# A change to a kernel

A Trainium2 kernel in raw Bass. Each change is traced through the code before it is run; then its result is given, and at the end why.

## The inputs

From the reference program:

~~~python
D_MODEL = 1024
BATCH = 1
SEQ = 2048
DEPTH = 1
CHUNK = 64
Q_BLOCK = 128
EPS = 1e-6
MLA_HEADS = 8
MLA_NOPE = 64
MLA_ROPE = 32
MLA_V = 64
MLA_QK = MLA_NOPE + MLA_ROPE
Q_LORA = 768
KV_LORA = 256
ROPE_THETA = 10000.0
MLA_WIDTH = MLA_HEADS * MLA_V
HG_HEADS = 8
HG_DK = 64
HG_DV = 64
HG_KEY_WIDTH = HG_HEADS * HG_DK
HG_WIDTH = HG_HEADS * HG_DV
HG_BLOCK = 32
N_BRANCH = 2
IN_SPLITS = (Q_LORA, KV_LORA, MLA_ROPE, MLA_WIDTH,
             HG_KEY_WIDTH, HG_KEY_WIDTH, HG_WIDTH, HG_WIDTH,
             N_BRANCH * D_MODEL)
D_IN = sum(IN_SPLITS)
kernel_name = "hybrid_mla_hgrn2_gated_merge"
_drawn_inputs = setup_inputs
def setup_inputs(seed: int = 0) -> dict:
    key = jax.random.key(seed)
    ks = jax.random.split(key, 14)
    def nrm(k, shape, fan_in):
        return jax.random.normal(k, shape, jnp.float32) * (fan_in ** -0.5)
    def gain(k, shape):
        return 1.0 + 0.02 * jax.random.normal(k, shape, jnp.float32)
    return {
        "x": jax.random.normal(ks[0], (BATCH, SEQ, D_MODEL), jnp.float32),
        "g_pre": gain(ks[1], (DEPTH, D_MODEL)),
        "w_in": nrm(ks[2], (DEPTH, D_MODEL, D_IN), D_MODEL),
        "b_gate": 0.01 * jax.random.normal(ks[3], (DEPTH, N_BRANCH * D_MODEL), jnp.float32),
        "g_q": gain(ks[4], (DEPTH, Q_LORA)),
        "w_uq": nrm(ks[5], (DEPTH, Q_LORA, MLA_HEADS * MLA_QK), Q_LORA),
        "g_kv": gain(ks[6], (DEPTH, KV_LORA)),
        "w_ukv": nrm(ks[7], (DEPTH, KV_LORA, MLA_HEADS * (MLA_NOPE + MLA_V)), KV_LORA),
        "lb_logits": 0.1 * jax.random.normal(ks[8], (DEPTH + 1, HG_KEY_WIDTH), jnp.float32),
        "g_hgrn": gain(ks[9], (DEPTH, HG_DV)),
        "w_branch_a": nrm(ks[10], (DEPTH, MLA_WIDTH, D_MODEL), MLA_WIDTH),
        "w_branch_b": nrm(ks[11], (DEPTH, HG_WIDTH, D_MODEL), HG_WIDTH),
        "w_out": nrm(ks[12], (DEPTH, D_MODEL, D_MODEL), D_MODEL),
        "g_post": gain(ks[13], (DEPTH, D_MODEL)),
    }
def setup_inputs(seed=0):
    import zlib
    import numpy as np
    out = dict(_drawn_inputs(seed))
    spreads = {}
    factors = {'b_gate': 8.0, 'g_q': 8.0, 'g_kv': 8.0, 'g_hgrn': 3.768, 'g_post': 3.88}
    for name, (base, spread) in spreads.items():
        noise = np.random.default_rng([zlib.crc32(name.encode()), seed]).standard_normal(out[name].shape)
        drawn = base * np.exp(spread * noise) if base else spread * noise
        out[name] = __import__('jax').numpy.asarray(drawn.astype(out[name].dtype))
    for name, factor in factors.items():
        out[name] = (out[name] * factor).astype(out[name].dtype)
    return out
~~~

## The kernel

This version passes the check below. Parts that the changes do not touch are left out, as marked.

~~~python
import numpy as np
import concourse.bass as bass
from concourse import mybir
from contextlib import ExitStack
from collections import namedtuple
F32 = mybir.dt.float32
F32R = mybir.dt.float32r
ALU = mybir.AluOpType
ACT = mybir.ActivationFunctionType
AX = mybir.AxisListType
ds = bass.ds
P = 128
S = 2048
D = 1024
KD = D // P
TT = S // P
BLK = 512
NB = S // BLK
TPB = BLK // P
EPS = 1e-6
HEADS = 8
NOPE, ROPE, VD = 64, 32, 64
QK = NOPE + ROPE
Q_LORA, KV_LORA = 768, 256
KQ, KKV = Q_LORA // P, KV_LORA // P
# ... lines 26 to 29 left out
HG_BLOCK = 64
HG_MID = HG_BLOCK // 2
PAIRS = HEADS // 2
NCH = S // HG_BLOCK
W = HEADS * VD
# ... lines 35 to 43 left out
N_LORA = KQ + KKV
# ... lines 45 to 48 left out
N_FM = T_ML + 2 * KD
# ... lines 50 to 65 left out
KH = KD // 2
FW, TW = P, W // 2
# ... lines 68 to 79 left out
def input_projection(nc, plain_hi, plain_lo, sums_hi, sums_lo, shared, early, x, g_pre, w_in, b_gate, lb_logits, g_hgrn, ident_d, causal_d,
                     projT, gateTok, hgTok, rsRow, rsTok):
    SEQ = projection_units()
# ... lines 83 to 118 left out
    with ExitStack() as ctx:
        def sb(name, shape, dt=F32):
            return ctx.enter_context(nc.sbuf_tensor(name, shape, dt))
        def sem(name):
            sems.append(nc.alloc_semaphore(name))
            return sems[-1]
        with nc.sbuf_tensor("t_raw", [P, KD, W], F32) as t_raw, nc.sbuf_tensor("t_hi", [P, 2, KH, TW], F32R) as t_hi, \
                nc.sbuf_tensor("t_lo", [P, 2, KH, TW], F32R) as t_lo:
            pass
        with nc.sbuf_tensor("c_room", [P, 14, BLK], F32), nc.sbuf_tensor("c_sum_hi", [P, BLK], F32R) as c_sum_hi, \
                nc.sbuf_tensor("c_sum_lo", [P, BLK], F32R) as c_sum_lo:
            pass
        x_tile = sb("x_tile", [P, 2, TPB, D])
        with nc.sbuf_tensor("t_first", [P, 2, TPB * TW], F32) as t_first:
            pass
        with nc.sbuf_tensor("c_squares", [P, 2, 2, BLK], F32) as c_squares:
# ... lines 135 to 137 left out
        with nc.sbuf_tensor("t_second", [P, 2, TPB * TW], F32) as t_second:
            pass
        outs = sb("outs", [P, 4, BLK])
        gain = sb("gain", [P, KD])
# ... lines 142 to 159 left out
        ident = shared.ident
# ... lines 161 to 180 left out
        w_hi_ready = sem("w_hi_ready")
        w_ready = sem("w_ready")
        prod_done = sem("prod_done")
# ... lines 184 to 192 left out
        next_in = sem("next_in")
# ... lines 194 to 225 left out
        def slot_free(u, i):
# ... lines 227 to 237 left out
            of = {("F", "P"): (4, 5, 6, 3), ("F", "F"): (4, 5, 6, 3), ("T", "T"): (4, 5, 6, 3), ("T", "F"): (3, 3, 6, 6),
# ... lines 239 to 318 left out
        with nc.Block() as block:
            @block.sync
            def _(sp):
# ... lines 322 to 347 left out
                def load_next_constants():
                    sp.dma_start(shared.causal[:], causal_d).then_inc(next_const, 16)
                    sp.dma_start(shared.bias, b_gate.rearrange("o (k p) -> p (o k)", p=P),
                                 allow_slow_non_contiguous=True).then_inc(next_const, 16)
                    for row in range(2):
                        sp.dma_start(shared.lb_in[:, row], lb_logits[row:row + 1].rearrange("o (h p) -> p (o h)", p=P),
                                     allow_slow_non_contiguous=True).then_inc(next_const, 16)
                    sp.dma_start(shared.gain[:], g_hgrn[0:1, :].to_broadcast([P, VD])).then_inc(next_const, 16)
                def place(u, half, second):
                    p, of, n = SEQ[u]
# ... lines 358 to 368 left out
                for j in range(TPB):
                    load_x(0, j)
                    if j == 1:
                        sp.dma_start(ident[:], ident_d).then_inc(const_in, 16)
                        sp.dma_start(gain[:], g_pre.rearrange("o (k p) -> p (o k)", p=P),
                                     allow_slow_non_contiguous=True).then_inc(const_in, 16)
# ... lines 375 to 432 left out
            def _(pool):
# ... lines 434 to 437 left out
                def first_sums(u):
                    (b11, b12), (b21, b22) = raw_blocks(u)
                    n, room = 4 * sums_before(u), sum_room(u)
# ... lines 441 to 708 left out
            def _(dve):
# ... lines 710 to 732 left out
                def lo_of_operand(m):
                    u = UNIT_OF[m]
                    dve.wait_ge(w_hi_ready, m + 1)
                    if kind(u) == "R":
                        dve.tensor_tensor(rope_w[:, :, ROPE:2 * ROPE], rope_raw[:], rope_w[:, :, 0:ROPE].bitcast(F32), ALU.subtract)\
                           .then_inc(w_ready, 1)
# ... lines 739 to 742 left out
                    dve.tensor_tensor(slot_lo(u, i), operand(u, i), slot_hi(u, i).bitcast(F32), ALU.subtract).then_inc(w_ready, 1)
# ... lines 744 to 761 left out
                def combine(m):
# ... lines 763 to 767 left out
                    if kind(u) == "P":
                        if i in (1, 3):
                            dve.wait_ge(prod_done, m + 1)
# ... lines 771 to 784 left out
                    if i in (U2_AT, U3_AT, C22_AT, C21_AT, C12_AT):
                        dve.wait_ge(prod_done, m + 1)
# ... lines 787 to 872 left out
                dve.wait_ge(next_in, 80)
            @block.tensor
            def _(pe):
# ... lines 876 to 914 left out
                def plain_product(u, i):
                    p, half, second = SEQ[u][0], i // 2, i % 2
                    pe.wait_ge(w_ready, OB[u] + 2 * second + 2)
# ... lines 918 to 925 left out
                    last.then_inc(prod_done, 1)
                def product(u, i):
                    pe.wait_ge(w_ready, OB[u] + i + 1)
# ... lines 929 to 949 left out
                    last.then_inc(prod_done, 1)
# ... lines 951 to 961 left out
                def rope_products(u):
                    p = SEQ[u][0]
                    pe.wait_ge(w_ready, OB[u] + 1)
# ... lines 965 to 970 left out
                    last.then_inc(prod_done, 1)
# ... lines 972 to 994 left out
                pe.transpose(bank[0:2 * TT, 6, 0:P], c_rstd[:], ident[:]).then_inc(c_row_turned, 1)
    clear_semaphores(nc, sems)
class Shared:
    def __init__(self, nc, ctx):
        def sb(name, shape, dt=F32):
            return ctx.enter_context(nc.sbuf_tensor("shared_" + name, shape, dt))
# ... lines 1001 to 1003 left out
        self.ident = sb("ident", [P, P])
        self.causal = sb("causal", [P, P], mybir.dt.int32)
        self.gain = sb("gain", [P, VD])
        small = sb("small", [P, P // 2])
        self.bias = small[:, 0:2 * KD]
        self.lb_in = small[:, 16:16 + 2 * PAIRS].rearrange("p (r h) -> p r h", r=2)
        self.lb_tmp = small[:, 24:24 + 3 * PAIRS].rearrange("p (r h) -> p r h", r=3)
        self.lb = small[:, 36:36 + PAIRS]
        self.span = small[:, 40:40 + PAIRS]
        self.kv_gain = small[:, 44:44 + KKV]
        self.kv_weights = self.w_raw[:].rearrange("p u k n -> p u (k n)")
        self.v_raw0 = sb("v_raw0", [P, D])
        self.kv_latents = self.v_raw0[:].rearrange("p (t n) -> p t n", n=BLK)
        self.ket = self.w_hi[:, 0].rearrange("p (u k) n -> p u (k n)", u=2)
class Early:
    def __init__(self, nc, ctx):
        def sb(name, shape, dt=F32):
            return ctx.enter_context(nc.sbuf_tensor("early_" + name, shape, dt))
# ... lines 1022 to 1034 left out
class Recurrence:
    def __init__(self, nc, ctx):
        CPB = BLK // HG_BLOCK
        def sb(name, shape, dt=F32):
            return ctx.enter_context(nc.sbuf_tensor("d_" + name, shape, dt))
# ... lines 1040 to 1052 left out
        self.o_sum = sb("o_sum", [P, 2, TPB, VD])
        self.inside = sb("inside", [P, BLK], mybir.dt.bfloat16)
        self.v_raw = sb("v_raw", [P, TPB, 2 * VD])
        self.v = sb("v", [P, TPB, 2, 2 * VD], F32R)
        self.mean = sb("mean", [P, 2 * TPB])
# ... lines 1058 to 1066 stand in the diff
            return ctx.enter_context(nc.sbuf_tensor("small_" + name, shape, dt))
        self.ident = sb("ident", [P, P])
        self.fold = sb("fold", [P, VD])
        self.early_q = sb("early_q", [P, P], F32R)
        self.late_k = sb("late_k", [P, P], F32R)
        self.mask_raw = sb("mask_raw", [P, 2, P])
        self.chunk_min = sb("chunk_min", [P, 2, NB])
        self.least = sb("least", [P, 2])
# ... lines 1075 to 1081 stand in the diff
    CPT = P // HG_BLOCK
    FIRST_PLACES = 8, 11, 11, 14, 15, (16, 16)
    PLACES = 0, 1, 1, 8, 9, (11, 12)
    HALVES = (slice(0, 64), slice(64, P))
    sems = []
    with ExitStack() as ctx:
        def sem(name):
            sems.append(nc.alloc_semaphore("d_" + name))
            return sems[-1]
        w_raw = [early.w_raw, shared.w_raw[:, 1]]
        w_hi = [early.w_hi, shared.w_hi[:, 1]]
        w_lo = [early.w_lo, shared.w_lo[:, 1]]
        q_in2, f_in2 = early.q_in, early.f_in
        v_raw = [early.v_raw, own.v_raw[:]]
        v = [early.v, own.v]
        ket = shared.ket
# ... lines 1098 to 1103 left out
        ident, causal, bias, gain, lb, span = shared.ident, shared.causal, shared.bias, shared.gain, shared.lb, shared.span
# ... lines 1105 to 1114 left out
        prod_done = sem("prod_done")
# ... lines 1116 to 1161 left out
        next_in = sem("next_in")
# ... lines 1163 to 1169 left out
        with nc.Block() as block:
            @block.sync
            def _(sp):
# ... lines 1173 to 1204 left out
                for arrived in qf_in:
                    sp.sem_inc(arrived, 32)
                for blk in range(NB):
                    unit(0, blk, blk)
# ... lines 1209 to 1214 stand in the diff
                sp.wait_ge(w_split, UNITS)
                sp.dma_start(shared.kv_weights, w_ukv.rearrange("(k p) n -> p k n", p=P)).then_inc(next_in, 16)
# ... lines 1217 to 1223 stand in the diff
                pool.memset(eps[:], EPS).then_inc(const_set, 1)
                pool.memset(masked[:], 0.0).then_inc(const_set, 1)
                pool.memset(decay[:], 0.0).then_inc(const_set, 1)
                pool.memset(states[:], 0.0).then_inc(const_set, 1)
# ... lines 1228 to 1251 left out
            def _(act):
                def logits(n, j):
                    act.wait_ge(prod_done, n * NJ + (j + 1))
# ... lines 1255 to 1262 left out
                def log_f(pair, n, u, trips):
# ... lines 1264 to 1268 left out
                    act.activation(e[:], f_in2[:, u], ACT.Ln, scale=span[:, ds(pair, 1)], bias=lb[:, ds(pair, 1)]).then_inc(ln_ready, 1)
# ... lines 1270 to 1272 left out
                def factors(n):
# ... lines 1274 to 1278 left out
                    act.activation(e[:], cum[:], ACT.Exp, scale=-1.0).then_inc(down_ready, 1)
                def round_unit(n, u):
# ... lines 1281 to 1283 left out
                    act.activation(ki[:, 0], e[:], ACT.Copy).then_inc(ki_hi, 1)
# ... lines 1285 to 1287 left out
                    act.activation(qd[:, 0], q_in2[:, u], ACT.Copy).then_inc(qd_hi, 1)
                def round_weights(n, u):
                    act.wait_ge(w_arrived[u], n * 8 + (16 - 8 * u))
                    if not is_first(n - 1):
                        act.wait_ge(prod_done, n * NJ - NJ)
                    act.activation(w_hi[u], w_raw[u], ACT.Copy).then_inc(w_hi_done, 1)
                def inverse_rms(n):
                    act.wait_ge(mean_ready, n + 1)
                    act.activation(logm[:], mean[:], ACT.Ln, bias=eps[:, 0:1], scale=1.0 / VD).then_inc(log_ready, 1)
                    act.wait_ge(log_ready, n + 1)
                    act.activation(rms[:], logm[:], ACT.Exp, scale=-0.5).then_inc(rms_ready, 1)
                def unit(pair, blk, n, more):
                    u = blk % 2
                    act.wait_ge(ket_turned, n + 1)
                    act.activation(ket[:, 0], bank[:, B_TURN[0]], ACT.Copy).then_inc(ket_hi, 1)
# ... lines 1303 to 1305 left out
                    for hh in range(2):
                        act.wait_ge(masked_ready, n * 2 + (hh + 1))
                        act.activation(a_hl[:, hh, 0], masked[:, hh], ACT.Copy).then_inc(a_hi, 1)
                    act.wait_ge(carried, n + 1)
                    for c in range(CPT):
                        act.wait_ge(updated, n * CPT + (c + 1))
                        act.activation(chunk_c(HALVES[1], c),
                                       bank[HALVES[1], B_UPD + c].rearrange("p (t h v) -> p t h v", h=2, v=VD)[:, :, 1],
                                       ACT.Copy).then_inc(upd_act, 1)
# ... lines 1315 to 1318 left out
                    act.activation(s_hl[:, :, 0], states[:, :, 1:CPB + 1].rearrange("p v c -> p c v"), ACT.Copy).then_inc(s_hi, 1)
# ... lines 1320 to 1322 left out
                    for hh in range(2):
                        act.wait_ge(o_done, n * 2 + (hh + 1))
                        act.activation(o_fm[:, hh], bank[:, B_SCORE + hh], ACT.Copy).then_inc(o_fm_ready, 1)
# ... lines 1326 to 1347 left out
            def _(dve):
# ... lines 1349 to 1377 left out
                def scaled_by_gain(n):
                    dve.wait_ge(normed, n + 1)
                    dve.wait_ge(o_stored, n * 16 + 16)
                    dve.tensor_tensor(o_out[:].rearrange("p t h n -> p h t n"), o_sum[:],
                                      gain[:].unsqueeze(1).unsqueeze(1).to_broadcast([P, 2, TPB, VD]), ALU.mult).then_inc(o_ready, 1)
# ... lines 1383 to 1439 left out
                dve.tensor_scalar(gain[:], gain[:], -1.0, None, ALU.mult).then_inc(inside_set, 1)
# ... lines 1441 to 1455 left out
            def _(pe):
# ... lines 1457 to 1493 left out
                def from_states(n):
                    pe.wait_ge(s_lo, n + 1)
                    for c in range(CPB):
                        own = slice(c * HG_BLOCK, (c + 1) * HG_BLOCK)
# ... lines 1498 to 1527 left out
                def unit(n, u, places):
                    for g in range(NJ * KD):
# ... lines 1530 to 1535 left out
                        last = three_products(pe, bank[:, j], (w_hi[u][:, k], w_lo[u][:, k]),
                                              (hT_hi[:, j, k], hT_lo[:, j, k]), k == 0, k == KD - 1)
                        if k == KD - 1:
                            last.then_inc(prod_done, 1)
# ... lines 1540 to 1545 left out
    kept = [o_stored] + stored
    clear_semaphores(nc, [x for x in sems if x not in kept])
    def outputs_stored(engine):
        engine.wait_ge(o_stored, 16 + 16 * UNITS)
        for x in stored:
# ... lines 1551 to 1557 stand in the diff
    E_LAST = E_END - Q_EV
    ROWS_BESIDE = {(1, NB - 1, i): rows for i, rows in enumerate(((0, 1), (2, 3), (4, 5), (6,), (7,), (8,)))}
    RING, OUTS, TURNED = 6, 4, 5
# ... lines 1561 to 1567 stand in the diff
    TILES = (tuple(range(KQ, N_LORA)), tuple(range(KQ)))
    N_WKV, N_WQ = 2 * KKV, 3 * KQ
    sems = []
    with ExitStack() as ctx:
        def sb(name, shape, dt=F32):
            return ctx.enter_context(nc.sbuf_tensor("b_" + name, shape, dt))
# ... lines 1574 to 1580 stand in the diff
        wk_lo = sb("wk_lo", [P, KKV, W], F32R)
        wv_hi = sb("wv_hi", [P, KKV, W], F32R)
        wv_lo = sb("wv_lo", [P, KKV, W], F32R)
        out = sb("out", [P, OUTS, 2, BLK], F32R)
        turned = sb("turned", [P, TURNED, BLK])
# ... lines 1586 to 1588 left out
        c_hi, c_lo = [], []
        for u in range(2):
            c_hi.append(sb(f"c_hi{u}", [P, N_LORA, BLK], F32R))
            c_lo.append(sb(f"c_lo{u}", [P, N_LORA, BLK], F32R))
        wq_hi = sb("wq_hi", [P, KQ, X_END], F32R)
        wq_lo = sb("wq_lo", [P, KQ, X_END], F32R)
        k_x = sb("k_x", [NB * HALF_ROPE, 2, BLK])
        k_cs = sb("k_cs", [NB * HALF_ROPE, 2, BLK])
        k_t = sb("k_t", [NB * HALF_ROPE, 2, BLK])
# ... lines 1598 to 1609 stand in the diff
        cs_in = sem("cs_in")
        k_in = sem("k_in")
        c_hi_ready = sem("c_hi_ready")
        c_ready = [sem("ckv_ready"), sem("cq_ready")]
        cs_ready = sem("cs_ready")
        prod_done = sem("prod_done")
# ... lines 1616 to 1629 left out
        def products_of(g, blk):
            return number(g, blk, EVICTIONS[g] - 1) + 1
        def bank_of(e):
            return e % RING if e < E_LAST else (0, 1, 6, 7)[(e - E_LAST) % 4]
        def turn_use(g, blk, i):
            return TURN_USES.index((g, blk, i))
# ... lines 1636 to 1672 stand in the diff
        PREPARED = [(KV, 0, 0), (KV, 0, 1)] + [job[1:] for e in NUMBERS for job in BESIDE.get(e, ()) if job[0] == "c"]
        PREPARED_AT = {c: n for n, c in enumerate(PREPARED)}
        def banks_read(pe):
            pe.wait_ge(const_in, 32)
            pe.wait_ge(turned_ready, turn_use(Q, NB - 1, Q_EV - 1) + 1)
        def sync(sp, attend):
            def load_c(blk, g):
                first, end = TILES[g][0], TILES[g][-1] + 1
                sp.dma_start(c_lo[blk % 2][:, first:end].bitcast(F32),
                             projT[first:end, :, block_cols(blk)].rearrange("k p n -> p k n")).then_inc(c_in[blk % 2][g], 16)
                load_rs(blk, g)
            def load_rs(blk, g):
                sp.dma_start(rs[:, g, blk % 2], rsRow[g:g + 1, block_cols(blk)].to_broadcast([P, BLK])).then_inc(rs_in[blk % 2][g], 16)
            def load_c_again(blk, g):
                sp.wait_ge(prod_done, products_of(g, blk - 2))
# ... lines 1688 to 1690 left out
            def store(g, blk, i):
                e, cols = number(g, blk, i), block_cols(blk)
                if g == KV and i >= V_AT:
# ... lines 1694 to 1696 left out
                for part in range(2):
                    src = out[:, e % OUTS, part].bitcast(F32)
                    if g == KV and i < V_AT:
                        dma = sp.dma_start(knT[i, part, :, cols], src)
                    elif g == KV:
                        dma = sp.dma_start(vTok[blk * TPB + i - V_AT, :, part * BLK:(part + 1) * BLK], src)
                    elif i < X_AT:
                        dma = sp.dma_start(qnT[i, part, :, cols], src)
                    else:
                        dma = sp.dma_start(qpT[part, i - X_AT, :, cols], src)
                    dma.then_inc(stored[e % OUTS], 16)
            def stored_up_to(n):
# ... lines 1709 to 1727 stand in the diff
                    store(g, blk, i)
                    if (g, blk, i) == (Q, 3, 0):
                        sp.wait_ge(w_ready, len(W_PARTS))
                        sp.wait_ge(prod_done, products_of(KV, NB - 1))
# ... lines 1732 to 1734 left out
        def gpsimd(pool, attend):
            def load_cs(blk):
                for part, row in ((0, NOPE), (1, QK + HALF_ROPE)):
                    for h in range(HEADS):
                        pool.dma_start(cos_sin[h * HALF_ROPE:(h + 1) * HALF_ROPE, part],
                                     rope_d[row:row + HALF_ROPE, block_cols(blk)]).then_inc(cs_in, 16)
            def load_k():
                for blk in range(NB):
                    to, cols = slice(blk * HALF_ROPE, (blk + 1) * HALF_ROPE), block_cols(blk)
                    for part, row in ((0, NOPE), (1, QK + HALF_ROPE)):
                        for low in range(2):
                            rows = slice(low * ROPE + part * HALF_ROPE, low * ROPE + (part + 1) * HALF_ROPE)
                            pool.dma_start((k_x, k_t)[low][to, part], projT[T_PE, rows, cols]).then_inc(k_in, 16)
                        pool.dma_start(k_cs[to, part], rope_d[row:row + HALF_ROPE, cols]).then_inc(k_in, 16)
            def store_k(y):
                pool.wait_ge(k_lo, y + 1)
                for blk in range(NB):
                    for part in range(2):
                        pool.dma_start(kpT[part, y * HALF_ROPE:(y + 1) * HALF_ROPE, block_cols(blk)],
                                     k_out[blk * HALF_ROPE:(blk + 1) * HALF_ROPE, part].bitcast(F32)).then_inc(k_stored, 16)
            def stored_up_to(n):
# ... lines 1756 to 1762 stand in the diff
            load_cs(1)
            store_k(1)
            pool.wait_ge(cs_ready, 4)
            load_cs(2)
            pool.wait_ge(w_ready, len(W_PARTS))
            pool.wait_ge(prod_done, products_of(KV, NB - 1))
# ... lines 1769 to 1772 left out
            for of in range(2):
                attend.load_first_queries(pool, of)
            pool.wait_ge(cs_ready, 6)
            load_cs(3)
            for of in range(2, NB):
                stored_up_to(number(Q, of, 0) + Q_EV)
                attend.load_first_queries(pool, of)
# ... lines 1780 to 1791 stand in the diff
            def evict(g, blk, i):
                e = number(g, blk, i)
                if e >= OUTS:
                    act.wait_ge(stored[e % OUTS], e // OUTS * 32)
                if g == KV and i >= V_AT:
                    t = blk * TPB + i - V_AT
                    act.wait_ge(const_in, 32)
                    act.wait_ge(prod_done, e + 1)
                    act.activation(out[:, e % OUTS].rearrange("p a (h c n) -> p (a h) c n", c=2, n=VD)[:, :, 0],
                                   per_head(bank[:, bank_of(e)], VD), ACT.Copy, scale=rstd[:, t:t + 1]).then_inc(v_hi, 1)
                else:
                    use = turn_use(g, blk, i)
                    act.wait_ge(turned_ready, use + 1)
                    act.activation(out[:, e % OUTS, 0], turned[:, use % TURNED], ACT.Copy).then_inc(out_hi, 1)
            def round_shared_key(y):
# ... lines 1807 to 1809 left out
                act.activation(k_out[:, 0], k_t[:, 0], ACT.Copy).then_inc(k_hi, 1)
            for m in range(KKV):
                round_weights(m)
                prepare(KV, 0, m)
            for m in range(KKV, N_WKV):
                round_weights(m)
            for g, blk in BLOCKS:
                for i in range(EVICTIONS[g]):
                    evict(g, blk, i)
                    for job in BESIDE.get((g, blk, i), ()):
# ... lines 1820 to 1827 stand in the diff
                    if (g, blk, i) in KEY_TURNS:
# ... lines 1829 to 1837 stand in the diff
                dve.wait_ge(c_hi_ready, n + 1)
                dve.tensor_tensor(c_lo[u][:, tile], raw_latents(g, blk, m), c_hi[u][:, tile].bitcast(F32), ALU.subtract)\
                   .then_inc(c_ready[g], 1)
            def scaled_table(blk):
                dve.wait_ge(cs_in, 16 * 2 * HEADS * (blk + 1))
# ... lines 1843 to 1848 left out
            def scale(g, blk, i):
                e, use = number(g, blk, i), turn_use(g, blk, i)
                dve.wait_ge(prod_done, e + 1)
# ... lines 1852 to 1865 left out
            def rotate(blk):
# ... lines 1867 to 1871 left out
                dve.wait_ge(prod_done, e1 + 1)
# ... lines 1873 to 1875 left out
                dve.wait_ge(prod_done, e2 + 1)
# ... lines 1877 to 1901 left out
            for g, blk in BLOCKS:
                for i in range(EVICTIONS[g]):
# ... lines 1904 to 1921 left out
                    for job in BESIDE.get((g, blk, i), ()):
                        if job[0] == "c":
                            prepare(*job[1:])
                        else:
                            split_weights(N_WKV + job[1])
                    for y, (of, at, _) in enumerate(KEY_TURNS):
                        if (g, blk) == (of, at) and i in (0, 2):
                            (turn_shared_key, split_shared_key)[i // 2](y)
        def tensor(pe, attend):
            def bank_read(e):
                g, blk, i = NUMBERS[e]
                if g == KV and i >= V_AT:
                    pe.wait_ge(v_lo, blk * TPB + i - V_AT + 1)
                elif i < X_AT:
                    pe.wait_ge(turned_ready, turn_use(g, blk, i) + 1)
                else:
                    pe.wait_ge(cross_ready, blk * 4 + 2 * (i - X_AT + 1))
            for g, blk in BLOCKS:
# ... lines 1940 to 1948 stand in the diff
                    if users:
                        bank_read(users[-1])
                    dst, depth = bank[:, bank_of(e)], len(TILES[g])
# ... lines 1952 to 1957 stand in the diff
                        if g == KV and i < V_AT:
                            a, b = (wk_hi[:, k, of], wk_lo[:, k, of]), (c_hi[u][:, tile], c_lo[u][:, tile])
                        elif g == KV:
                            a, b = (c_hi[u][:, tile, of], c_lo[u][:, tile, of]), (wv_hi[:, k], wv_lo[:, k])
                        else:
                            a, b = (wq_hi[:, k, of], wq_lo[:, k, of]), (c_hi[u][:, tile], c_lo[u][:, tile])
                        last = three_products(pe, dst, a, b, k == 0, k == depth - 1)
                    last.then_inc(prod_done, 1)
                    if (g, blk, i) == (Q, NB - 1, 0):
                        pe.wait_ge(turned_ready, turn_use(Q, NB - 2, X_AT - 1) + 1)
# ... lines 1968 to 1989 left out
def attention(nc, small, latent, qnT, qpT, knT, kpT, vTok, ident_d, oA):
# ... lines 1991 to 1994 left out
    TILE_AT, TILES = {}, 0
# ... lines 1996 to 2028 left out
    with ExitStack() as ctx:
        def sb(name, shape, dt=F32):
            return ctx.enter_context(nc.sbuf_tensor(name, shape, dt))
        def sem(name):
            sems.append(nc.alloc_semaphore("c_" + name))
            return sems[-1]
# ... lines 2035 to 2044 left out
        ident, fold, early_q, late_k, mask_raw = small.ident, small.fold, small.early_q, small.late_k, small.mask_raw
# ... lines 2046 to 2074 left out
        def load_first_keys(sp):
            for half in range(2):
                sp.dma_start(fold[half * VD:(half + 1) * VD, :], ident_d[0:VD, 0:VD]).then_inc(const_in, 16)
            for part in range(2):
                sp.dma_start(k_sb[0][0:NOPE, part].bitcast(F32), knT[0, part, 0:NOPE]).then_inc(first_k, 16)
        def load_first_values(sp):
            sp.dma_start(v_sb[0][:].bitcast(F32), vTok[:, :, 0:P].rearrange("t p n -> p t n")).then_inc(first_v, 16)
        def load_first_shared_key(sp):
            for part in range(2):
                sp.dma_start(k_sb[0][PE_ROWS, part].bitcast(F32), kpT[part]).then_inc(first_k, 16)
        def load_first_queries(sp, blk):
            cols = slice(blk * BLK, (blk + 1) * BLK)
            for part in range(2):
                sp.dma_start(q_sb[0][0:NOPE, part, cols].bitcast(F32), qnT[0, part, 0:NOPE, cols]).then_inc(first_q[blk], 16)
                for y in range(2):
                    sp.dma_start(q_sb[0][NOPE + y * (ROPE // 2):NOPE + (y + 1) * (ROPE // 2), part, cols].bitcast(F32),
                                 qpT[part, y, 0:ROPE // 2, cols]).then_inc(first_q[blk], 16)
# ... lines 2092 to 2148 left out
        def scores_done(engine):
            engine.wait_ge(qk_done, HEADS * CHUNKS)
        def scores_read(engine):
            engine.wait_ge(exp_done, HEADS * PIECES + 1)
        def tiles_read(engine):
            engine.wait_ge(pv_done, HEADS * TILES + 1 + RING)
        def banks_read(engine):
            engine.wait_ge(turn_read, HEADS * TURNS + 1)
            engine.wait_ge(o_copied, HEADS * NB + 1)
# ... lines 2158 to 2172 left out
        def sync(sp, output):
            for part in range(2):
                sp.dma_start(k_sb[1][PE_ROWS, part].bitcast(F32), kpT[part]).then_inc(head_in[1], 16)
            def load_head(i, u):
                for part in range(2):
# ... lines 2178 to 2180 left out
                    for y in range(2):
                        sp.dma_start(q_sb[u][NOPE + y * (ROPE // 2):NOPE + (y + 1) * (ROPE // 2), part].bitcast(F32),
                                     qpT[part, y, ds(i * ROPE + u * (ROPE // 2), ROPE // 2), :]).then_inc(head_in[u], 16)
# ... lines 2184 to 2186 left out
                sp.dma_start(v_sb[u][:].bitcast(F32),
                             vTok[:, :, ds(i * (2 * P) + u * P, P)].rearrange("t p n -> p t n")).then_inc(head_in[u], 16)
# ... lines 2189 to 2216 left out
        def scalar(act, output):
            def hi_part(h, tile):
# ... lines 2219 to 2222 left out
                act.wait_ge(pv_done, h * TILES + (at + 2))
                act.activation(pT[:, at % RING, 0, r0 * P:], turn[TURN_AT[tile] % TURN_RING][:, r0 * P:], ACT.Copy)\
                   .then_inc(hi_ready, 1)
            act.wait_ge(latent.k_stored, 16 * 4 * NB)
# ... lines 2227 to 2368 left out
def merge_and_output(nc, small, attend, x, oA, oB, gateTok, projT, w_branch_a, w_branch_b, w_out, g_post, result):
    sems = []
    with ExitStack() as ctx:
        def sb(name, shape, dt=F32):
            return ctx.enter_context(nc.sbuf_tensor("e_" + name, shape, dt))
        def sem(name):
            sems.append(nc.alloc_semaphore("e_" + name))
            return sems[-1]
# ... lines 2377 to 2379 left out
        with nc.sbuf_tensor("e_second_branch", [P, TPB, 2, BLK], F32) as second_branch:
# ... lines 2381 to 2384 left out
        with nc.sbuf_tensor("e_first_branch", [P, TPB, 2, BLK], F32) as first_branch:
# ... lines 2386 to 2393 left out
        gain = sb("gain", [P, D])
# ... lines 2395 to 2402 left out
        ident = small.ident
# ... lines 2404 to 2439 left out
        Q = 2 * TPB
# ... lines 2441 to 2481 left out
        def round_weights(act, blk, m):
# ... lines 2483 to 2485 left out
            act.activation(wb_hi[:, m % 2], wb_raw[:, m % 2], ACT.Copy).then_inc(wb_rounded, 1)
# ... lines 2487 to 2492 left out
        def round_uT(act, blk, p, br):
            for k in range(KW):
# ... lines 2495 to 2497 left out
                act.activation(uT[:, br, k, 0], bank[:, B_TURN + k], ACT.Copy).then_inc(uT_hi, 1)
# ... lines 2499 to 2529 left out
        def sync(sp):
# ... lines 2531 to 2542 left out
            sp.dma_start(gain[:], g_post[0:1, :].to_broadcast([P, D])).then_inc(const_in, 16)
# ... lines 2544 to 2597 left out
        def scalar(act):
# ... lines 2599 to 2603 left out
            def block_work(blk, more, first=False):
                for m in range(KD):
# ... lines 2606 to 2612 left out
                    act.activation(mT[m][:, 0], part_a[:], ACT.Copy).then_inc(m_hi, 1)
                    if more and m < EARLY:
                        sigmoid_of_gate(blk + 1, m)
                    if first:
                        act.wait_ge(wo_in[m % 2], 16 * (m // 2 + 1))
                        act.activation(wo_hi[:, m], y[:, m % 2], ACT.Copy).then_inc(wo_rounded, 1)
                for t in range(TPB):
# ... lines 2620 to 2627 left out
                    act.activation(std[:], ss[:, 0:1], ACT.Sqrt, bias=eps[:, 0:1], scale=1.0 / D).then_inc(std_ready, 1)
# ... lines 2629 to 2637 left out
        def vector(dve):
# ... lines 2639 to 2653 left out
            def block_work(blk, more, first=False):
# ... lines 2655 to 2672 left out
                for t in range(TPB):
# ... lines 2674 to 2678 left out
                    dve.scalar_tensor_tensor(y[:, t % 2], bank[:, PAIR_AT[slot]:PAIR_AT[slot] + 2].rearrange("p b n -> p (b n)"), rstd[:, 0:1],
                                             gain[:], ALU.mult, ALU.mult).then_inc(y_scaled, 1)
# ... lines 2681 to 2728 left out
def hybrid_mla_hgrn2_gated_merge(nc, x, g_pre, w_in, b_gate, g_q, w_uq, g_kv, w_ukv, lb_logits, g_hgrn,
# ... lines 2730 to 2732 left out
    projT = scratch("projT", N_FM, P, S)
    gateTok = scratch("gateTok", 2, TT, P, W)
    hgTok = scratch("hgTok", TT, P, W)
    qnT = scratch("qnT", PAIRS, 2, P, S)
    qpT = scratch("qpT", 2, 2, P, S)
    knT = scratch("knT", PAIRS, 2, P, S)
    kpT = scratch("kpT", 2, ROPE, S)
    vTok = scratch("vTok", TT, P, HEADS * P)
    rsRow = scratch("rsRow", 2, S)
    rsTok = scratch("rsTok", P, TT)
    oA = scratch("oA", TT, P, W)
    oB = scratch("oB", TT, P, W)
    with ExitStack() as ctx:
        plain_hi = ctx.enter_context(nc.sbuf_tensor("plain_hi", [P, 2, KD, BLK], F32R))
        plain_lo = ctx.enter_context(nc.sbuf_tensor("plain_lo", [P, 2, KD, BLK], F32R))
        with ExitStack() as room:
            own = Recurrence(nc, room)
        sums_hi = ctx.enter_context(nc.sbuf_tensor("sums_hi", [P, 4, KD // 2, BLK], F32R))
        sums_lo = ctx.enter_context(nc.sbuf_tensor("sums_lo", [P, 4, KD // 2, BLK], F32R))
# ... lines 2752 to 2766 stand in the diff
    with nc.Block() as block:
        @block.sync
        def _(sp):
            output.first_counts(sp, None, None)
            outputs_stored(sp)
            latent.sync(sp, attend)
# ... lines 2773 to 2775 left out
        def _(pool):
            attend.masks(pool)
            latent.gpsimd(pool, attend)
# ... lines 2779 to 2799 left out
    clear_semaphores(nc, recurrence_sems + latent_sems + attend_sems + output_sems)
# ... lines 2801 to 2814 left out
    data = {name: inputs[name] for name in _INS}
    data = {name: a.reshape(a.shape[-2:]) for name, a in data.items()}
# ... lines 2817 to 2827 left out
~~~

## The check

Each version is built for the chip and then run in the instruction-level simulator with its race detector on. The run must end, and the outputs must be finite and agree with the reference within bounds. A version can fail by a data race, a semaphore race, a deadlock, NaN or inf, wrong values, a read of memory that it has not written, or a refusal by the build. The simulator fills memory that was never written with NaN and refuses most reads of bytes that still belong to an earlier tile. The race detector takes semaphore waits and drains, with what follows from them, as order. Queue order serves between TensorE's matmuls and transposes, except in the row-tile case below; on another engine it does not order a compute instruction's write after an earlier compute instruction's read, whatever the distance. It also counts as data races, when nothing orders them, two engines on one PSUM bank and 32-partition quadrant, reads included; two matmuls from different row tiles of one tiling mode into one bank and quadrant; and two Pool instructions in which different Q7 cores both read or both write the same 16 partitions, the cores being counted from each operand's start partition. A wait on an engine's compute instruction covers its earlier compute instructions. Most reads of SBUF or PSUM bytes last written under another tensor's name are refused, padding included.

## Change 1, to the kernel above

~~~diff
--- before.py
+++ after.py
@@ -1058,9 +1058,21 @@
         self.logm = sb("logm", [P, 2 * TPB])
         self.rms = sb("rms", [P, 2 * TPB])
         self.eps = sb("eps", [P, 1])
+        sb("pad", [P, 727])
+        self.wq_rest = sb("wq_rest", [P, KQ - 2, HEADS * QK])
+    def beside_early(self, nc, ctx):
+        def sb(name, shape, dt=F32):
+            return ctx.enter_context(nc.sbuf_tensor("d_" + name, shape, dt))
+        sb("pad0", [P, 896])
+        self.wq_two = sb("wq_two", [P, 2, HEADS * QK])
+        sb("pad1", [P, P * TPB])
+        self.next_latents = sb("next_latents", [P, KKV, BLK])
+        self.stored_from(nc, ctx)
     def stored_from(self, nc, ctx):
         self.stage = ctx.enter_context(nc.sbuf_tensor("d_stage", [P, 2, BLK], F32))
         self.o_out = ctx.enter_context(nc.sbuf_tensor("d_o_out", [P, TPB, 2, VD], F32))
+        ctx.enter_context(nc.sbuf_tensor("d_pad2", [P, BLK], F32))
+        self.q_gain = ctx.enter_context(nc.sbuf_tensor("d_q_gain", [P, KQ], F32))
 class Small:
     def __init__(self, nc, ctx):
         def sb(name, shape, dt=F32):
@@ -1075,7 +1087,7 @@
         self.sums = sb("sums", [P, NB, TPB, 2])
         self.total = sb("total", [P, TPB])
         self.inv = sb("inv", [P, TPB])
-def merge_logits_and_recurrence(nc, hT_hi, hT_lo, shared, early, own, w_in, projT, hgTok, oB, w_ukv, g_kv):
+def merge_logits_and_recurrence(nc, hT_hi, hT_lo, shared, early, own, w_in, projT, hgTok, oB, w_ukv, g_kv, w_uq, g_q):
     UNITS = PAIRS * NB
     NJ = 2
     CPB = BLK // HG_BLOCK
@@ -1209,6 +1221,11 @@
                 with sp.Fori(1, PAIRS - 1) as pair:
                     for blk in range(NB):
                         unit(pair, blk, pair * NB + blk)
+                w_uq_v = w_uq.rearrange("(k p) n -> p k n", p=P)
+                sp.dma_start(own.wq_rest[:], w_uq_v[:, 2:]).then_inc(next_in, 16)
+                sp.dma_start(own.wq_two[:], w_uq_v[:, 0:2]).then_inc(next_in, 16)
+                sp.dma_start(own.next_latents[:], projT[KQ:N_LORA, :, BLK:2 * BLK].rearrange("k p n -> p k n")).then_inc(next_in, 16)
+                sp.dma_start(own.q_gain[:], g_q.rearrange("o (k p) -> p (o k)", p=P), allow_slow_non_contiguous=True).then_inc(next_in, 16)
                 for blk in range(NB - 1):
                     unit(PAIRS - 1, blk, (PAIRS - 1) * NB + blk, True)
                 sp.dma_start(shared.kv_gain, g_kv.rearrange("o (k p) -> p (o k)", p=P), allow_slow_non_contiguous=True).then_inc(next_in, 16)
@@ -1217,7 +1234,7 @@
                 sp.dma_start(shared.kv_latents, projT[KQ:N_LORA, :, 0:BLK].rearrange("k p n -> p k n")).then_inc(next_in, 16)
                 store_o(NB - 2, UNITS - 2)
                 store_o(NB - 1, UNITS - 1)
-                sp.wait_ge(next_in, 48)
+                sp.wait_ge(next_in, 112)
             @block.gpsimd
             def _(pool):
                 pool.sem_inc(v_split, 1)
@@ -1551,7 +1568,7 @@
             engine.wait_ge(x, 16 + 16 * UNITS)
     return kept, outputs_stored
 PE_ROWS, ROT_ROWS = slice(NOPE, QK), slice(QK, P)
-def latent_projections(nc, small, shared, projT, rsRow, rsTok, g_q, w_uq, rope_d, ident_d, qnT, qpT, knT, kpT, vTok):
+def latent_projections(nc, small, shared, own, projT, rsRow, rsTok, rope_d, ident_d, qnT, qpT, knT, kpT, vTok):
     V_AT, KV_EV = PAIRS, PAIRS + TPB
     X_AT, Q_EV = PAIRS, PAIRS + 2
     E_END = NB * (KV_EV + Q_EV)
@@ -1561,7 +1578,7 @@
     HALF_ROPE = ROPE // 2
     X1, X2, X_END = W, W + P, W + 2 * P
     KV, Q = 0, 1
-    BLOCKS = ((KV, 0), (KV, 1), (Q, 0), (KV, 2), (Q, 1), (KV, 3), (Q, 2), (Q, 3))
+    BLOCKS = ((KV, 0), (Q, 0), (KV, 1), (KV, 2), (Q, 1), (KV, 3), (Q, 2), (Q, 3))
     EVICTIONS, TURNS = (KV_EV, Q_EV), (PAIRS, Q_EV)
     NUMBERS = [(g, blk, i) for g, blk in BLOCKS for i in range(EVICTIONS[g])]
     TURN_USES = [(g, blk, i) for g, blk in BLOCKS for i in range(TURNS[g])]
@@ -1574,7 +1591,7 @@
         def sem(name):
             sems.append(nc.alloc_semaphore("b_" + name))
             return sems[-1]
-        wq_raw = sb("wq_raw", [P, KQ, HEADS * QK])
+        sb("room", [P, KQ, HEADS * QK])
         wkv_raw = shared.kv_weights
         sb("spare", [P, KKV, HEADS * P])
         wk_hi = sb("wk_hi", [P, KKV, W], F32R)
@@ -1598,12 +1615,11 @@
         k_out = sb("k_out", [NB * HALF_ROPE, 2, BLK], F32R)
         rs = sb("rs", [P, 2, 2, BLK])
         ident = small.ident
-        gain = sb("gain", [P, N_LORA])
+        sb("gain", [P, N_LORA])
         rstd = sb("rstd", [P, TT])
         bank = ctx.enter_context(nc.psum_tensor("bankB", [P, 8, BLK], F32))
         const_in = sem("const_in")
         rs_in = [[sem(f"rs_in{u}_{g}") for g in range(2)] for u in range(2)]
-        wq_in = sem("wq_in")
         w_hi_ready = sem("w_hi_ready")
         w_ready = sem("w_ready")
         c_in = [[sem(f"c_in{u}_{g}") for g in range(2)] for u in range(2)]
@@ -1636,37 +1652,48 @@
         def block_cols(blk):
             return slice(blk * BLK, (blk + 1) * BLK)
         wkv_v = wkv_raw.rearrange("p k (h n) -> p k h n", n=P)
-        wq_v = wq_raw[:].rearrange("p k (h n) -> p k h n", n=QK)
         def per_head(ap, n):
             return ap.rearrange("p (h n) -> p h n", n=n)
+        def raw_query_weights(k):
+            raw = own.wq_two[:, k] if k < 2 else own.wq_rest[:, k - 2]
+            return raw.rearrange("p (h n) -> p h n", n=QK)
         def gain_of(k):
-            return gain[:, k:k + 1] if k < KQ else shared.kv_gain[:, k - KQ:k - KQ + 1]
+            return own.q_gain[:, k:k + 1] if k < KQ else shared.kv_gain[:, k - KQ:k - KQ + 1]
         def raw_latents(g, blk, m):
-            return shared.kv_latents[:, m] if (g, blk) == (KV, 0) else c_lo[blk % 2][:, TILES[g][m]].bitcast(F32)
-        KV_PARTS = [(hi[:, k], lo[:, k], wkv_v[:, k, :, n0:n0 + NOPE], NOPE, KQ + k)
+            if g == KV and blk < 2:
+                return (shared.kv_latents, own.next_latents)[blk][:, m]
+            return c_lo[blk % 2][:, TILES[g][m]].bitcast(F32)
+        KV_PARTS = [(per_head(hi[:, k], NOPE), per_head(lo[:, k], NOPE), wkv_v[:, k, :, n0:n0 + NOPE], KQ + k)
                     for hi, lo, n0 in ((wk_hi, wk_lo, 0), (wv_hi, wv_lo, NOPE)) for k in range(KKV)]
-        Q_PARTS = [(wq_hi[:, k, to:to + HEADS * n], wq_lo[:, k, to:to + HEADS * n], wq_v[:, k, :, of:of + n], n, k)
-                   for k in range(KQ) for to, of, n in ((0, 0, NOPE), (X1, NOPE, HALF_ROPE), (X2, NOPE + HALF_ROPE, HALF_ROPE))]
-        W_PARTS = KV_PARTS + Q_PARTS
+        Q_PARTS = [(per_head(wq_hi[:, k, 0:W], NOPE), per_head(wq_lo[:, k, 0:W], NOPE), raw_query_weights(k)[:, :, 0:NOPE], k)
+                   for k in range(KQ)]
+        X_PARTS = [(per_head(wq_hi[:, k, to:to + P], HALF_ROPE), per_head(wq_lo[:, k, to:to + P], HALF_ROPE),
+                    raw_query_weights(k)[:, :, of:of + HALF_ROPE], k)
+                   for k in range(KQ) for to, of in ((X1, NOPE), (X2, NOPE + HALF_ROPE))]
+        W_PARTS = KV_PARTS + Q_PARTS + X_PARTS
         KEY_TURNS = ((KV, 2, 0), (Q, 1, 0))
         BESIDE = {}
         def beside(g, blk, i, *jobs):
             BESIDE[g, blk, i] = jobs
+        beside(KV, 0, 0, ("w", 0), ("w", 1))
+        for i in range(4):
+            beside(KV, 0, 1 + i, ("w", 2 + i), ("c", Q, 0, i))
+        beside(KV, 0, 5, ("c", Q, 0, 4), ("c", Q, 0, 5))
+        beside(KV, 0, 6, ("w", 6), ("w", 7), ("w", 8))
+        beside(KV, 0, 7, ("w", 9), ("w", 10), ("w", 11))
+        beside(Q, 0, 0, ("w", 12), ("w", 13), ("w", 14))
+        beside(Q, 0, 1, ("w", 15), ("w", 16), ("w", 17))
+        beside(Q, 0, 2, ("c", KV, 1, 0), ("c", KV, 1, 1))
         for i in range(2):
-            beside(KV, 0, i, ("c", KV, 1, i))
-        for i in range(6):
-            beside(KV, 0, 2 + i, ("w", 2 * i), ("w", 2 * i + 1))
+            beside(Q, 0, 3 + i, ("c", KV, 2, i))
         for i in range(3):
-            beside(KV, 1, i, ("w", 12 + 2 * i), ("w", 13 + 2 * i))
-        for i in range(4):
-            beside(KV, 1, 3 + i, ("c", Q, 0, i))
-        beside(KV, 1, 7, ("c", Q, 0, 4), ("c", Q, 0, 5))
-        for blk in (0, 1):
-            for i in range(2):
-                beside(Q, blk, 1 + i, ("c", KV, blk + 2, i))
-            for i in range(3):
-                beside(Q, blk, 3 + i, ("c", Q, blk + 1, i))
-                beside(KV, blk + 2, i, ("c", Q, blk + 1, 3 + i))
+            beside(KV, 1, 1 + i, ("c", Q, 1, i))
+            beside(KV, 2, i, ("c", Q, 1, 3 + i))
+        for i in range(2):
+            beside(Q, 1, 1 + i, ("c", KV, 3, i))
+        for i in range(3):
+            beside(Q, 1, 3 + i, ("c", Q, 2, i))
+            beside(KV, 3, i, ("c", Q, 2, 3 + i))
         beside(Q, 2, 1, ("c", Q, 3, 0), ("c", Q, 3, 1))
         for i in range(4):
             beside(Q, 2, 2 + i, ("c", Q, 3, 2 + i))
@@ -1709,19 +1736,16 @@
                 for slot, s in enumerate(stored):
                     sp.wait_ge(s, 32 * ((n - slot + OUTS - 1) // OUTS))
             load_rs(0, KV)
-            sp.dma_start(gain[:, 0:KQ], g_q.rearrange("o (k p) -> p (o k)", p=P),
-                         allow_slow_non_contiguous=True).then_inc(wq_in, 16)
+            load_c(0, Q)
             sp.dma_start(rstd[:], rsTok).then_inc(const_in, 16)
             sp.dma_start(ident[:], ident_d).then_inc(const_in, 16)
-            load_c(1, KV)
-            sp.dma_start(wq_raw[:], w_uq.rearrange("(k p) n -> p k n", p=P)).then_inc(wq_in, 16)
-            load_c(0, Q)
+            load_rs(1, KV)
             for g, blk in BLOCKS:
                 for i in range(EVICTIONS[g]):
-                    if (g, blk, i) == (KV, 1, KV_EV - 2):
+                    if (g, blk, i) == (Q, 0, 0):
                         load_c_again(2, KV)
-                    if (g, blk, i) == (Q, 0, 1):
                         load_c(1, Q)
+                    if (g, blk, i) == (KV, 2, 1):
                         load_c_again(3, KV)
                     if g == Q and blk in (1, 2) and i == 0:
                         load_c_again(blk + 1, Q)
@@ -1756,7 +1780,7 @@
                 for slot, s in enumerate(stored):
                     pool.wait_ge(s, 32 * ((n - slot + OUTS - 1) // OUTS))
             load_cs(0)
-            pool.wait_ge(prod_done, products_of(KV, 1))
+            pool.wait_ge(w_ready, len(W_PARTS))
             load_k()
             store_k(0)
             pool.wait_ge(cs_ready, 2)
@@ -1780,12 +1804,14 @@
             pool.wait_ge(turned_ready, len(TURN_USES))
         def scalar(act, attend):
             def round_weights(m):
-                hi, lo, raw, n, k = W_PARTS[m]
-                act.activation(per_head(hi, n), raw, ACT.Copy, scale=gain_of(k)).then_inc(w_hi_ready, 1)
+                hi, lo, raw, k = W_PARTS[m]
+                act.activation(hi, raw, ACT.Copy, scale=gain_of(k)).then_inc(w_hi_ready, 1)
             def prepare(g, blk, m):
                 tile, u = TILES[g][m], blk % 2
-                if (g, blk) != (KV, 0):
-                    act.wait_ge(c_in[u][g], blk // 2 * 16 + (0 if (g, u) == (KV, 0) else 16))
+                if g == Q or blk >= 2:
+                    act.wait_ge(c_in[u][g], blk // 2 * 16 + (0 if g == KV else 16))
+                if (g, blk) == (Q, 1):
+                    act.wait_ge(w_ready, len(W_PARTS))
                 if blk >= 2:
                     act.wait_ge(prod_done, products_of(g, blk - 2))
                 act.activation(c_hi[u][:, tile], raw_latents(g, blk, m), ACT.Copy).then_inc(c_hi_ready, 1)
@@ -1820,8 +1846,6 @@
                         if job[0] == "c":
                             prepare(*job[1:])
                         else:
-                            if job[1] == 0:
-                                act.wait_ge(wq_in, 32)
                             round_weights(N_WKV + job[1])
                     for row in ROWS_BESIDE.get((g, blk, i), ()):
                         attend.first_exponentials(act, row)
@@ -1829,9 +1853,9 @@
                         round_shared_key(KEY_TURNS.index((g, blk, i)))
         def vector(dve, attend):
             def split_weights(m):
-                hi, lo, raw, n, k = W_PARTS[m]
+                hi, lo, raw, k = W_PARTS[m]
                 dve.wait_ge(w_hi_ready, m + 1)
-                dve.scalar_tensor_tensor(per_head(lo, n), raw, gain_of(k), per_head(hi, n).bitcast(F32),
+                dve.scalar_tensor_tensor(lo, raw, gain_of(k), hi.bitcast(F32),
                                          ALU.mult, ALU.subtract).then_inc(w_ready, 1)
             def prepare(g, blk, m):
                 tile, n, u = TILES[g][m], PREPARED_AT[g, blk, m], blk % 2
@@ -1940,9 +1964,8 @@
                 u = blk % 2
                 for i in range(EVICTIONS[g]):
                     e = number(g, blk, i)
-                    if i == 0:
-                        if (g, blk) == (Q, 0):
-                            pe.wait_ge(w_ready, N_WKV + N_WQ)
+                    if (g, blk, i) == (Q, 0, X_AT):
+                        pe.wait_ge(w_ready, N_WKV + N_WQ)
                     if (g, blk, i) == (KV, 0, V_AT):
                         pe.wait_ge(w_ready, N_WKV)
                     users = [x for x in range(e) if bank_of(x) == bank_of(e)]
@@ -1952,6 +1975,8 @@
                     for k, tile in enumerate(TILES[g]):
                         if (g, blk, i) == (KV, 0, 0):
                             pe.wait_ge(w_ready, k + 1)
+                        if (g, blk, i) == (Q, 0, 0):
+                            pe.wait_ge(w_ready, N_WKV + k + 1)
                         if i == 0:
                             pe.wait_ge(c_ready[g], blk * len(TILES[g]) + k + 1)
                         of = slice(i % V_AT * P, (i % V_AT + 1) * P) if g == KV else slice(i * P, (i + 1) * P)
@@ -2752,15 +2777,14 @@
         shared = Shared(nc, ctx)
         with ExitStack() as room:
             early = Early(nc, room)
-            room.enter_context(nc.sbuf_tensor("early_pad", [P, 3968], F32))
-            own.stored_from(nc, room)
+            own.beside_early(nc, room)
         input_projection(nc, plain_hi, plain_lo, sums_hi, sums_lo, shared, early, x, g_pre, w_in, b_gate, lb_logits, g_hgrn, ident, causal,
                          projT, gateTok, hgTok, rsRow, rsTok)
         recurrence_sems, outputs_stored = merge_logits_and_recurrence(nc, plain_hi, plain_lo, shared, early, own, w_in, projT, hgTok,
-                                                                      oB, w_ukv, g_kv)
+                                                                      oB, w_ukv, g_kv, w_uq, g_q)
     with ExitStack() as ctx:
         small = Small(nc, ctx)
-        latent_sems, latent = latent_projections(nc, small, shared, projT, rsRow, rsTok, g_q, w_uq, rope, ident, qnT, qpT, knT, kpT, vTok)
+        latent_sems, latent = latent_projections(nc, small, shared, own, projT, rsRow, rsTok, rope, ident, qnT, qpT, knT, kpT, vTok)
         attend_sems, attend = attention(nc, small, latent, qnT, qpT, knT, kpT, vTok, ident, oA)
         output_sems, output = merge_and_output(nc, small, attend, x, oA, oB, gateTok, projT, w_branch_a, w_branch_b, w_out, g_post,
                                                result)
~~~

### Trace

1. Hunks in order.
- `Recurrence`: pad of 727, `wq_rest` [P,4,768]; `beside_early` adds 896 pad, `wq_two`, 512 pad, `next_latents`, then stage, `o_out`, `pad2`, `q_gain`.
- Recurrence sync: four more DMAs on `next_in`; final wait 48 to 112.
- Latent: `BLOCKS` puts (Q,0) second; `wq_raw` becomes `room`, `gain` an unused placeholder, `wq_in` is dropped.
- Part lists, `raw_latents` and the `BESIDE` schedule are rewritten.
- Sync: `load_c(0,Q)` early, `load_rs(1,KV)`, moved `load_c` calls. Pool: `load_k` waits on `w_ready`.
- ACT, DVE: `per_head` moves into the part lists; ACT, PE: waits change; the main function calls `beside_early`.

2. `next_in`. The 48 was three DMAs; four more make 7*16 = 112, and the wait takes the full total. Each transfer has its own destination. Consumers are in the later Block, after SP has waited. No partial count is trusted.

3. Do the pads keep stage and `o_out` in place? Old pad 3968; new 896+1536+512+1024 = 3968. Unchanged.

4. Addresses in floats, rounding each tensor to 32 bytes as a working assumption. Small: 128+64+128+128+256+8+8+32+8+8 = 768. Then room to 5376, spare 7424, four weight tensors 11520, out 15616, turned 18176. Lines 1586 to 1588 are left out; three 1024-float tensors would give 21248. Then c_hi0 to 25344, c_lo0 29440, c_hi1 33536, c_lo1 37632, wq_hi 42240, wq_lo 46848, k_x 47872, k_cs 48896, k_t 49920, k_out 50944, rs 52992, gain 53000, rstd 53016.
From the other side: plain 16384, sums to 32768, Shared (three 2048 tensors, 128, 128, 64, 64, 1024) to 40320. Early is partly left out; about 6656 gives 46976. Pad0 then puts `wq_two` at 47872, `next_latents` at 49920, stage 50944, `o_out` 51968, `q_gain` 52992 to 53000.
Independently of the guesses, `wq_two` to `next_latents` is 2048, as k_cs to k_out is; `next_latents` to `q_gain` is 3072, as k_out to gain is. The placement lines up: `wq_two` under k_cs/k_t, `next_latents` under k_out, `q_gain` under the unused gain. The end is 212,000 bytes for `q_gain` and 212,064 for rstd, against about 212,800. `wq_rest` (3072) has exactly the size of c_hi1 tiles 0 to 5, 29440 to 32512, below Shared. Own's hidden size prevents proof.

5. Who destroys `wq_two`? `load_k` writes k_cs and k_t. It now follows `pool.wait_ge(w_ready, len(W_PARTS))`, 4+6+12 = 22, incremented by DVE after `w_hi_ready`, so both readers are finished. This closes.

6. Who destroys `wq_rest`? c_hi1 tiles 0 to 5 are written by ACT in `prepare(Q,1,m)`, which has the new wait for 22. `prepare(KV,1,m)` writes tiles 6 and 7, from 32512 on. These tiles overlap `kv_weights` (32768 up); KV splits come before the DVE turn that ACT needed even in the old, earlier schedule, and PE needed `N_WKV` at V_AT. Now it is later still.

7. Who destroys `next_latents`? k_out is written in `round_shared_key` at (KV,2,0). The DVE reads it in the jobs beside (Q,0,2), before its `turn_shared_key` at (KV,2,0) whose result ACT rounds. ACT's precise wait is left out, but the data dependence gives it.

8. Does an earlier weight round hit `kv_gain` or `kv_latents`? They lie near 39276 and 39296 to 40320, inside wq_hi with k=2 beginning at 39168. Query part k=2 is job w2 beside (KV,0,1). Before it ACT passes `turned_ready` for that eviction, issued by a DVE that has prepared (KV,0) and split the KV weights (step 6). k=0 and k=1 stay below. Closed, with the DVE startup order inferred.

9. `load_c(1,Q)` at (Q,0,0) writes 33536 to 36608, over `kv_weights`. Just before it, `load_c_again(2,KV)` waits `prod_done` for `products_of(KV,0)` = 8; PE reached that only after `w_ready` 4. The overlap is ordered.

10. Counts for `c_in`. (KV,2): 2//2*16+0 = 16, one load. (KV,3): c_in[1][0] 16, also one, since `load_c(1,KV)` is gone. (Q,0) and (Q,1): 16. (Q,2) and (Q,3): 32. `load_rs(1,KV)` preserves the rs count. All agree.

11. Weights against PE. (Q,0,0) waits 4+k+1, up to 10; job w5 is beside (KV,0,4), the Q latents end beside (KV,0,5). The X parts end with w17 beside (Q,0,1); PE asks for 22 only at X_AT = 4. Can eviction of (Q,0,1) wait on that? No, its product needs just the first six parts. No cycle.

12. Preparation order. `PREPARED` is formed from `NUMBERS` and `BESIDE`, the order both engines execute. (KV,1) comes at (Q,0,2), before PE block (KV,1); (KV,2) at (Q,0,3) and (Q,0,4), whose load is issued at sync (Q,0,0). (Q,1) spans (KV,1,1..3) and (KV,2,0..2), before (Q,1). (KV,3) loads at sync (KV,2,1) and is prepared at (Q,1,1..2). Each arrives before use.

13. Could the DVE table work deadlock? `scaled_table` call sites are in left-out lines 1904 to 1921. `load_cs(0)` comes first on Pool, and `load_cs(1)` follows `store_k(0)`, needing (KV,2,0), still before (Q,1). If table 0 were tied to (KV,1) the new order would fail; no printed line says so.

14. Operands. `per_head` moved into the lists gives the same [P,8,n] shapes; ACT and DVE read SBUF, with [P,1] fp32 scalars from `q_gain`. DMA destinations start at dim 0 on 128 partitions. The names `d_wq_two`, `d_wq_rest`, `d_next_latents` and `d_q_gain` are each written by their own DMA and read under that name.

15. Stage and `o_out` lie under rs; `load_rs(0,KV)` and the early `load_c(0,Q)` follow `outputs_stored(sp)`. Ordered.

16. The riskiest access is ACT writing c_hi1 tiles 0 to 5 over `wq_rest`, closed by `act.wait_ge(w_ready, len(W_PARTS))`; next is Pool over `wq_two`. What remains is hidden placement and the table call site. The forecast is a pass.

Verdict before the run: it passes the check (chance of passing: 82 in 100).

### Result

The version passed the check.

## Why change 1 passed

A near version read memory that it had not written, or went out of bounds:

~~~text
RuntimeError: Attempt to read data for sbuf tensor shared_small (id: 39) accessed memory that's potentially conflicting with
  - b_wq_hi (line 1589, 
~~~

From that version to this one:

~~~diff
--- before.py
+++ after.py
@@ -1012,5 +1012,4 @@
         self.span = small[:, 40:40 + PAIRS]
         self.kv_gain = small[:, 44:44 + KKV]
-        self.q_gain = small[:, 46:46 + KQ]
         self.kv_weights = self.w_raw[:].rearrange("p u k n -> p u (k n)")
         self.v_raw0 = sb("v_raw0", [P, D])
@@ -1073,4 +1072,6 @@
         self.stage = ctx.enter_context(nc.sbuf_tensor("d_stage", [P, 2, BLK], F32))
         self.o_out = ctx.enter_context(nc.sbuf_tensor("d_o_out", [P, TPB, 2, VD], F32))
+        ctx.enter_context(nc.sbuf_tensor("d_pad2", [P, BLK], F32))
+        self.q_gain = ctx.enter_context(nc.sbuf_tensor("d_q_gain", [P, KQ], F32))
 class Small:
     def __init__(self, nc, ctx):
@@ -1225,5 +1226,5 @@
                 sp.dma_start(own.wq_two[:], w_uq_v[:, 0:2]).then_inc(next_in, 16)
                 sp.dma_start(own.next_latents[:], projT[KQ:N_LORA, :, BLK:2 * BLK].rearrange("k p n -> p k n")).then_inc(next_in, 16)
-                sp.dma_start(shared.q_gain, g_q.rearrange("o (k p) -> p (o k)", p=P), allow_slow_non_contiguous=True).then_inc(next_in, 16)
+                sp.dma_start(own.q_gain[:], g_q.rearrange("o (k p) -> p (o k)", p=P), allow_slow_non_contiguous=True).then_inc(next_in, 16)
                 for blk in range(NB - 1):
                     unit(PAIRS - 1, blk, (PAIRS - 1) * NB + blk, True)
@@ -1615,4 +1616,5 @@
         rs = sb("rs", [P, 2, 2, BLK])
         ident = small.ident
+        sb("gain", [P, N_LORA])
         rstd = sb("rstd", [P, TT])
         bank = ctx.enter_context(nc.psum_tensor("bankB", [P, 8, BLK], F32))
@@ -1657,5 +1659,5 @@
             return raw.rearrange("p (h n) -> p h n", n=QK)
         def gain_of(k):
-            return shared.q_gain[:, k:k + 1] if k < KQ else shared.kv_gain[:, k - KQ:k - KQ + 1]
+            return own.q_gain[:, k:k + 1] if k < KQ else shared.kv_gain[:, k - KQ:k - KQ + 1]
         def raw_latents(g, blk, m):
             if g == KV and blk < 2:
~~~

The easiest break is the query gain. ACT reads it in each query `round_weights`, DVE again in `split_weights`, up to part 22 of `W_PARTS`, while the lists write `wq_hi`. By the trace's layout, which leans on hidden sizes, `wq_hi` starts at float 37632 with 768 per tile. Its k=2 tile is then 39168 to 39936, and `shared_small` is 39232 to 39296.

The near version kept the gain in `small[:, 46:46 + KQ]`. The first k=2 write falls on those bytes, and the k=2 split and all later parts still read them. The message names that pair: a read of `shared_small` against `b_wq_hi`.

The passing version holds it with `self.q_gain = ctx.enter_context(nc.sbuf_tensor("d_q_gain", [P, KQ], F32))` after `d_pad2`, at about 52992, and with `sb("gain", [P, N_LORA])`, which nothing writes. Without that placeholder `rstd` would likely take 52992 and its load would land on the gain (not run).

`kv_gain` stays in `shared_small`, but only the four KV parts read it, ahead of query part 2. The deciding rule is the check's, repeated by the message: most reads of bytes that another tensor has taken are refused under the old name.

On a chip. No chip run of this version is shown, and a pass in the simulator leaves that open.

The trace in hindsight. The forecast was right. Step 4 decided it: it put `q_gain` "under the unused gain". Step 8 found `kv_gain` under the k=2 tile of `wq_hi`, the same overlap that broke the near version's query gain.

Step 13 is likely false in "`store_k(0)`, needing (KV,2,0)": on the DVE only the turn runs there. `split_shared_key` runs at i = 2, so the `k_lo` wait likely needs (KV,2,2); the increment is not printed. This still precedes (Q,1).

The other numbers recount correctly: 22 weight parts, 112 on `next_in`, 3968 floats of old padding, and 212,064 bytes.

Steps 4, 6, 7, 8 and 13 leaned on left-out lines. The pass settles for the simulator the doubts about hidden placement and about the table call site.

To carry over. When raw inputs are preloaded into memory that a later phase reuses, place each small operand (a gain as much as the weights) against every tensor the later phase writes before that operand's last read. Check that any placeholder over it is never written.
